# A change to a kernel

A Trainium2 kernel in raw Bass. Each change is traced through the code before it is run; then its result is given, and at the end why.

## The inputs

From the reference program:

~~~python
D_MODEL = 1024
BATCH = 1
SEQ = 1024
DEPTH = 1
DEC_BATCH = 8
DEC_SEQ = 8
PAST_LEN = 4096
PAGE_SIZE = 128
N_MEM = 256
D_CONV = 512
CONV_WIDTH = 31
N_HEADS = 8
HEAD_DIM = 64
D_ATT = N_HEADS * HEAD_DIM
N_IDX_HEADS = 8
IDX_DIM = 64
TOPK_MAX = 256
MEM_HEADS = 4
MEM_HEAD_DIM = 128
D_MEM = MEM_HEADS * MEM_HEAD_DIM
N_BRANCH = 3
D_FF = -(-8 * D_MODEL // (3 * 256)) * 256
Q_BLOCK = 128
EPS = 1e-6
NEG = -1e30
SPLITS = [2 * D_CONV, D_ATT, D_ATT, D_ATT, N_IDX_HEADS * IDX_DIM, IDX_DIM, N_IDX_HEADS, D_MEM, N_BRANCH * D_MODEL]
D_IN = sum(SPLITS)
kernel_name = 'hybrid_conv_dsa_mem_decoder_step'
_gather_rows = jax.vmap(lambda a, i: a[i])
_drawn_inputs = setup_inputs
def setup_inputs(seed: int = 0) -> dict:
    key = jax.random.key(seed)
    ks = jax.random.split(key, 32)
    f32 = jnp.float32
    n_pages = PAST_LEN // PAGE_SIZE
    n_used = DEC_BATCH * n_pages
    n_phys = n_used + max(1, n_used // 4)
    def nrm(k, shape, scale=1.0):
        return jax.random.normal(k, shape, f32) * scale
    def gain(k, shape):
        return 1.0 + 0.05 * jax.random.normal(k, shape, f32)
    page_table = jax.random.permutation(ks[0], n_phys)[:n_used].reshape(DEC_BATCH, n_pages).astype(jnp.int32)
    return {
        'x_prompt': nrm(ks[1], (BATCH, SEQ, D_MODEL)),
        'x_sample': nrm(ks[2], (DEC_BATCH, DEC_SEQ, D_MODEL)),
        'mem_prompt': nrm(ks[3], (BATCH, N_MEM, D_MODEL)),
        'cache_conv': nrm(ks[4], (DEPTH, DEC_BATCH, CONV_WIDTH - 1, D_CONV), 0.5),
        'cache_k': nrm(ks[5], (DEPTH, n_phys, PAGE_SIZE, N_HEADS, HEAD_DIM)),
        'cache_v': nrm(ks[6], (DEPTH, n_phys, PAGE_SIZE, N_HEADS, HEAD_DIM)),
        'cache_idx_k': nrm(ks[7], (DEPTH, n_phys, PAGE_SIZE, IDX_DIM)),
        'cache_mem_k': nrm(ks[8], (DEPTH, DEC_BATCH, N_MEM, MEM_HEADS, MEM_HEAD_DIM)),
        'cache_mem_v': nrm(ks[9], (DEPTH, DEC_BATCH, N_MEM, MEM_HEADS, MEM_HEAD_DIM)),
        'page_table': page_table,
        'g_mix': gain(ks[10], (DEPTH, D_MODEL)),
        'w_in': nrm(ks[11], (DEPTH, D_MODEL, D_IN), D_MODEL ** -0.5),
        'w_conv_dw': nrm(ks[12], (DEPTH, CONV_WIDTH, D_CONV), CONV_WIDTH ** -0.5),
        'b_conv_dw': nrm(ks[13], (DEPTH, D_CONV), 0.02),
        'g_conv_ln': gain(ks[14], (DEPTH, D_CONV)),
        'b_conv_ln': nrm(ks[15], (DEPTH, D_CONV), 0.02),
        'w_conv_out': nrm(ks[16], (DEPTH, D_CONV, D_MODEL), D_CONV ** -0.5),
        'w_att_out': nrm(ks[17], (DEPTH, D_ATT, D_MODEL), D_ATT ** -0.5),
        'g_mem': gain(ks[18], (DEPTH, D_MODEL)),
        'w_mem_kv': nrm(ks[19], (DEPTH, D_MODEL, 2 * D_MEM), D_MODEL ** -0.5),
        'w_mem_out': nrm(ks[20], (DEPTH, D_MEM, D_MODEL), D_MEM ** -0.5),
        'w_out': nrm(ks[21], (DEPTH, D_MODEL, D_MODEL), D_MODEL ** -0.5),
        'g_ffn': gain(ks[22], (DEPTH, D_MODEL)),
        'w_ffn_in': nrm(ks[23], (DEPTH, D_MODEL, 2 * D_FF), D_MODEL ** -0.5),
        'w_ffn_out': nrm(ks[24], (DEPTH, D_FF, D_MODEL), D_FF ** -0.5),
        'g_final': gain(ks[25], (D_MODEL,)),
    }
def setup_inputs(seed=0):
    import zlib
    import numpy as np
    out = dict(_drawn_inputs(seed))
    spreads = {}
    factors = {'b_conv_dw': 4.23, 'g_conv_ln': 2.88, 'b_conv_ln': 7.965}
    for name, (base, spread) in spreads.items():
        noise = np.random.default_rng([zlib.crc32(name.encode()), seed]).standard_normal(out[name].shape)
        drawn = base * np.exp(spread * noise) if base else spread * noise
        out[name] = __import__('jax').numpy.asarray(drawn.astype(out[name].dtype))
    for name, factor in factors.items():
        out[name] = (out[name] * factor).astype(out[name].dtype)
    return out
~~~

## The kernel

This version passes the check below. Parts that the changes do not touch are left out, as marked.

~~~python
from contextlib import ExitStack, contextmanager
import concourse.bass as bass
from concourse import mybir
F32 = mybir.dt.float32
F32R = mybir.dt.float32r
BF16 = mybir.dt.bfloat16
I32 = mybir.dt.int32
ALU = mybir.AluOpType
ACT = mybir.ActivationFunctionType
AX = mybir.AxisListType.X
P = 128
D = 1024
KD = D // P
NB3 = 3
SEQ = 1024
NSEQ, TDEC = 8, 8
NS = NSEQ * TDEC
NT = SEQ + NS
QB = SEQ // P
# ... lines 20 to 24 left out
HEADS, HD = 8, 64
DA = HEADS * HD
IDXD = 64
MH, MD = 4, 128
# ... lines 29 to 36 left out
NEG = -1e30
# ... lines 38 to 41 left out
Z_Q, Z_K, Z_QI, Z_C = 0, 4, 8, 12
# ... lines 43 to 69 left out
        self.eng, self.sem, self.n = eng, sem, 0
# ... lines 71 to 75 left out
    def __init__(self, m, name, src, dst, gain, chunks, spans, sq, rstd, banks, src_ready=None):
        self.m, self.src, self.dst, self.gain, self.chunks, self.spans = m, src, dst, gain, chunks, spans
        self.sq, self.rstd, self.banks, self.src_ready = sq, rstd, banks, src_ready
# ... lines 79 to 154 left out
class SplitGemm:
    def __init__(self, m, ctx, name, segments, kc):
        self.m, self.segments = m, segments
        def sb(n, dt):
            return ctx.enter_context(m.nc.sbuf_tensor(name + n, [P, 2, kc, P], dt))
# ... lines 160 to 251 left out
def stage_constants(nc, m):
# ... lines 253 to 255 left out
    with nc.Block() as block:
        @block.sync
        def _(sp):
            for t, (a, w) in enumerate(TOKEN_TILES):
                src = m.x_prompt[a:a + w, :] if a < SEQ else m.x_sample[:, :]
# ... lines 261 to 298 left out
def stage_inputs(nc, m):
    with ExitStack() as ctx:
# ... lines 301 to 307 left out
        with nc.Block() as block:
# ... lines 309 to 328 left out
            def evac(eng, copy, g, done):
                for t, (a, w) in enumerate(tiles):
                    eng.wait_ge(turned, 2 * t + g + 1)
                    bank = m.B[(2 * t + g) % 4][:, :].rearrange("p (k n) -> p k n", k=4)[:, :, 0:w]
                    copy(xT[:, 4 * g:4 * g + 4, a:a + w], bank).then_inc(done, 1)
# ... lines 334 to 345 left out
def project(nc, m, name, slab_of, n_iter, dst_chunk, per=4, spans=SPANS, src=None, dst=None):
    src = m.hT if src is None else src
    dst = m.z if dst is None else dst
# ... lines 349 to 353 left out
    with ExitStack() as ctx:
        ring = ctx.enter_context(nc.sbuf_tensor(name + "_ring", [P, per, KD, 2 * P], F32))
        with nc.Block() as block:
# ... lines 357 to 381 left out
            def evac(eng, copy, half):
                eng.sem_inc(empty[half], 1)
                with rounds(eng, 0, n_iter) as i:
                    for s in range(per):
                        for n, (a, w) in enumerate(spans):
                            eng.wait_ge(full[half], i * (per * ns) + (s * ns + n + 1))
# ... lines 388 to 390 left out
                eng.wait_ge(empty[half], n_iter * per * ns + 1)
# ... lines 392 to 397 left out
def stage_memory_kv(nc, m, mkvT, mkv):
    with ExitStack() as ctx:
        memx = ctx.enter_context(nc.sbuf_tensor("memx", [P, 2, D], F32))
        memT = ctx.enter_context(nc.sbuf_tensor("memT", [P, KD, NMEM], F32))
# ... lines 402 to 432 left out
        project(nc, m, "memkv", lambda q: wcols(m.w_mem_kv, q * 256, 256), 2, 0, per=2, spans=[(0, NMEM)],
                src=memT, dst=mkvT)
# ... lines 435 to 454 left out
def stage_memory_attention(nc, m, mkvT, mkv):
# ... lines 456 to 458 left out
    with ExitStack() as ctx:
        ck = ctx.enter_context(nc.sbuf_tensor("memc_k", [P, 2, 2, 512], F32))
        cv = ctx.enter_context(nc.sbuf_tensor("memc_v", [P, 2, 2, 512], F32))
        ckT = ctx.enter_context(nc.sbuf_tensor("memc_kT", [P, 4, NMEM], F32))
        prob = ctx.enter_context(nc.sbuf_tensor("mem_prob", [P, 2, MH, NMEM], F32))
        pT = ctx.enter_context(nc.sbuf_tensor("mem_probT", [P, MH, 2, P], F32))
        top = ctx.enter_context(nc.sbuf_tensor("mem_top", [P, 2, 4], F32))
        total = ctx.enter_context(nc.sbuf_tensor("mem_total", [P, 2, 4], F32))
# ... lines 467 to 471 left out
        with nc.Block() as block:
# ... lines 473 to 526 left out
            def _(dve):
                link = Link(dve, s_ch)
                def negmax(i):
                    a, w, s = tiles[i]
                    if s is not None:
                        dve.wait_ge(s_kT, s + 1)
                        for g in range(2):
                            cp = nc.vector.tensor_copy(ckT[:, 2 * g:2 * g + 2, :],
                                                       m.B[4 + g][:, :].rearrange("p (h n) -> p h n", h=2))
                        cp.then_inc(s_kTe, 1)
# ... lines 537 to 544 left out
                    nc.vector.tensor_scalar(top[0:w, i % 2, :], top[0:w, i % 2, :], -scale, None,
                                            ALU.mult).then_inc(s_neg, 1)
# ... lines 547 to 581 left out
def stage_conv(nc, m):
    UL = CW - 1
    with ExitStack() as ctx:
        u = ctx.enter_context(nc.sbuf_tensor("u_prompt", [P, KC, UL + SEQ], F32))
        us = ctx.enter_context(nc.sbuf_tensor("u_sample", [P, KC, NSEQ, UL + TDEC], F32))
# ... lines 587 to 589 left out
        s_zero = m.sem("u_zeroed")
# ... lines 591 to 593 left out
        with ExitStack() as ring_ctx:
# ... lines 595 to 599 left out
            with nc.Block() as block:
                @block.sync
                def _(sp):
# ... lines 603 to 612 left out
                    sp.dma_start(m.o_cs[:, 0:UL - TDEC, :], m.cache_conv[:, TDEC:UL, :]).then_inc(stored, 16)
                    sp.wait_ge(s_te, 5)
                    for s in range(NSEQ):
                        sp.dma_start(m.o_cs[s, UL - TDEC:UL, :], utok[s * TDEC:(s + 1) * TDEC, 1, :]).then_inc(stored, 16)
                    sp.dma_start(m.o_cp[:, :], utok[P - UL:P, 0, :]).then_inc(stored, 16)
                    sp.wait_ge(stored, 16 * (NSEQ + 2))
# ... lines 619 to 661 left out
                def _(dve):
                    nc.vector.memset(u[:, :, 0:UL], 0.0).then_inc(s_zero, 1)
# ... lines 664 to 666 left out
                    for g in range(2):
                        dve.wait_ge(s_t, g + 2)
                        for c in range(KC):
                            cp = nc.vector.tensor_copy(us[:, c, 4 * g:4 * g + 4, 0:UL],
                                                       m.B[7 - g][:, c * HR:(c + 1) * HR]
                                                       .rearrange("p (s r) -> p s r", s=4))
                        cp.then_inc(s_te, 1)
# ... lines 674 to 687 left out
                    for n in range(2):
                        dve.wait_ge(s_t, n + 4)
                        rows = P if n == 0 else NS
                        nc.vector.tensor_copy(utok[0:rows, n, :], m.B[6 + n][0:rows, :]).then_inc(s_te, 1)
                    dve.wait_ge(s_te, 5)
                    dve.wait_ge(s_zero, 1)
# ... lines 694 to 706 left out
        with nc.Block() as block:
# ... lines 708 to 720 left out
            def _(dve):
                for k in range(CW):
                    for c in range(KC):
                        if k >= 1:
                            dve.wait_ge(tap, 2 * ((k - 1) * KC + c + 1))
                        for dst, src in ((acc[:, c, 0:SEQ], u[:, c, k:k + SEQ]),
                                         (acc[:, c, SEQ:NT].rearrange("p (s t) -> p s t", s=NSEQ),
                                          us[:, c, :, k:k + TDEC])):
                            if k == 0:
                                nc.vector.tensor_scalar(dst, src, wdw[:, c, 0:1], m.bdw_sb[:, c:c + 1],
                                                        ALU.mult, ALU.add).then_inc(tap, 1)
                            else:
                                nc.vector.scalar_tensor_tensor(out=dst, in0=src, scalar=wdw[:, c, k:k + 1], in1=dst,
                                                               op0=ALU.mult, op1=ALU.add).then_inc(tap, 1)
# ... lines 735 to 784 left out
def stage_rows(nc, m):
    ntile = QB + 1
    tiles = [(t * P, P) for t in range(QB)] + [(SEQ, NS)]
    with ExitStack() as ctx:
# ... lines 789 to 795 left out
        with nc.Block() as block:
            @block.sync
            def _(sp):
                for a in (0, IDXD):
                    sp.dma_start(w[:, :, a:a + IDXD], wcols(m.w_in, O_KI, IDXD)).then_inc(w_in, 16)
                sp.dma_start(w[:, :, 2 * IDXD:], wcols(m.w_in, O_WI, HEADS)).then_inc(w_in, 16)
                sp.dma_start(m.branch_spill[:, S_C:S_C + KC, :], m.z[:, Z_C:Z_C + KC, :]).then_inc(stored, 16)
                for t, (a, n) in enumerate(tiles):
                    sp.wait_ge(s_kte, t + 1)
                    dst = m.o_kp[a:a + n, :] if a < SEQ else m.o_ks[:, :]
                    sp.dma_start(dst, krow[0:n, t % 2, :]).then_inc(k_out[t % 2], 16)
                    sp.wait_ge(s_kwe, t + 1)
                    dst = m.o_ip[a:a + n, :] if a < SEQ else m.o_is[:, :]
                    sp.dma_start(dst, m.kiw[0:n, t, 0:IDXD]).then_inc(stored, 16)
# ... lines 810 to 834 left out
            def _(act):
                for n, (a, cw) in enumerate(SPANS):
                    act.wait_ge(s_ki, n + 1)
                    nc.scalar.copy(m.kiT[:, a:a + cw], m.B[n][:, 0:cw]).then_inc(s_kie, 1)
                for t, (a, n) in enumerate(tiles):
# ... lines 840 to 842 left out
                    nc.scalar.copy(krow[0:n, t % 2, :], m.B[3 + t % 2][0:n, :]).then_inc(s_kte, 1)
                act.wait_ge(s_kie, 3)
            @block.vector
            def _(dve):
                for t, (a, n) in enumerate(tiles):
                    dve.wait_ge(s_kw, t + 1)
                    nc.vector.tensor_copy(m.kiw[0:n, t, :], m.B[7][0:n, 0:IDXD + HEADS]).then_inc(s_kwe, 1)
# ... lines 850 to 855 left out
MOFF = [P * b * (b + 1) // 2 for b in range(QB + 1)]
# ... lines 857 to 860 left out
NPAIR = NSEQ // 2
# ... lines 862 to 865 left out
def stage_prompt_scores(nc, m):
    def sl(b):
        return prompt_scores(m, b)
    with ExitStack() as c1:
        steps = [(b, h) for b in range(FB, QB) for h in range(HEADS)]
        s_dots, s_relu, s_acc, s_split = m.sem("pidx_dots"), m.sem("pidx_relu"), m.sem("pidx_acc"), m.sem("h_split")
        with nc.Block() as block:
# ... lines 873 to 904 left out
            def _(dve):
                for n, (b, h) in enumerate(steps):
# ... lines 907 to 909 left out
                    if h == 0:
                        nc.vector.tensor_scalar(sl(b), relu[:, n % 2, 0:L], w, None, ALU.mult).then_inc(s_acc, 1)
                    else:
                        dve.wait_ge(s_acc, n)
                        nc.vector.scalar_tensor_tensor(out=sl(b), in0=relu[:, n % 2, 0:L], scalar=w, in1=sl(b),
                                                       op0=ALU.mult, op1=ALU.add).then_inc(s_acc, 1)
# ... lines 916 to 920 left out
def stage_select(nc, m, sscore):
    def sl(b):
        return prompt_scores(m, b)
    with ExitStack() as ctx:
# ... lines 925 to 931 left out
        with nc.Block() as block:
# ... lines 933 to 956 left out
            def _(act):
                def evac_values(r, s, r0):
# ... lines 959 to 967 left out
                    act.dma_start(m.o_vp.rearrange("(t p) n -> p t n", p=P)[:, 4 * s:4 * s + 4, bass.ds(r * (2 * P), 2 * P)],
                                  gate[:, s, 0:SEQ].rearrange("p (t n) -> p t n", n=2 * P)).then_inc(gate_out[s], 16)
# ... lines 970 to 981 left out
                act.dma_start(m.o_vs[:, :], m.vsamp[:, :]).then_inc(vs_out, 16)
# ... lines 983 to 986 left out
            def _(dve):
                link = Link(dve, s_set)
                for b in range(FB):
                    if b:
                        nc.vector.memset(m.mask[:, MOFF[b]:MOFF[b] + P * b], 0.0)
                    cp = nc.vector.tensor_copy(m.mask[:, MOFF[b] + P * b:MOFF[b + 1]], m.trib[:, :])
# ... lines 993 to 1053 left out
def stage_prompt_attend(nc, m):
# ... lines 1055 to 1057 left out
    with ExitStack() as ctx:
        prob = ctx.enter_context(nc.sbuf_tensor("att_prob", [P, 3, SEQ], F32))
        pT = ctx.enter_context(nc.sbuf_tensor("att_probT", [P, 2, QB, P], F32))
        top = ctx.enter_context(nc.sbuf_tensor("att_top", [P, 2], F32))
        negtop = ctx.enter_context(nc.sbuf_tensor("att_negtop", [P, 2], F32))
        total = ctx.enter_context(nc.sbuf_tensor("att_total", [P, 2, HEADS], F32))
        outn = ctx.enter_context(nc.sbuf_tensor("att_out", [P, DA], F32))
# ... lines 1065 to 1068 left out
        s_pv, s_inv, s_on = m.sem("att_pv"), m.sem("att_inv"), m.sem("att_normed")
        s_ot, s_oe = m.sem("att_out_turned"), m.sem("att_out_placed")
        high = [sum(1 for (b, _) in steps[:n] if b >= 4) for n in range(ns + 1)]
        with nc.Block() as block:
# ... lines 1073 to 1078 left out
            def _(pe):
# ... lines 1080 to 1116 left out
                def turn_out(b):
                    pe.wait_ge(s_on, b + 1)
# ... lines 1119 to 1121 left out
                    mm.then_inc(s_ot, 1)
# ... lines 1123 to 1132 left out
            def _(dve):
# ... lines 1134 to 1153 left out
                def finish(b):
                    dve.wait_ge(s_pv, 8 * (b + 1))
                    nc.vector.reciprocal(total[:, b % 2, :], total[:, b % 2, :]).then_inc(s_inv, 1)
                    dve.wait_ge(s_inv, b + 1)
                    if b >= 1:
                        dve.wait_ge(s_ot, b)
                    nc.vector.tensor_tensor(outn[:, :].rearrange("p (h d) -> p h d", h=HEADS),
                                            m.B[6 + b % 2][:, :].rearrange("p (h d) -> p h d", h=HEADS),
                                            total[:, b % 2, :].unsqueeze(2).to_broadcast([P, HEADS, HD]),
                                            ALU.mult).then_inc(s_on, 1)
                    dve.wait_ge(s_ot, b + 1)
# ... lines 1165 to 1175 left out
            def _(act):
# ... lines 1177 to 1184 left out
                for n in range(ns + 2):
                    if n >= 2:
                        low_half(n - 2)
                    if n < ns:
# ... lines 1189 to 1192 left out
                        if h == 0 and b >= 2:
                            act.wait_ge(s_on, b - 1)
                        base = 1024 * (n % 2)
                        nc.scalar.activation(prob[:, n % 3, 0:P * (b + 1)], m.BB[:, base:base + P * (b + 1)], ACT.Exp,
                                             bias=negtop[:, n % 2:n % 2 + 1], scale=scale,
                                             accum_out=total[:, b % 2, h:h + 1]).then_inc(s_exp, 1)
PPC = 4
NC2 = NPAGE // (2 * PPC)
def stage_sample_setup(nc, m):
    s_set, s_tr = m.sem("samp_setup"), m.sem("samp_spread_turned")
    with nc.Block() as block:
        @block.vector
        def _(dve):
            link = Link(dve, s_set)
            link(nc.vector.memset(m.q_idx[:, :, :], 0.0))
            for par in range(2):
                for h in range(HEADS):
                    o = (h % 2) * 64
                    src = m.z[o:o + 64, Z_QI + h // 2, SEQ:NT].rearrange("p (i a t) -> p i a t", a=2, t=TDEC)
                    nc.vector.tensor_copy(m.q_idx[par * 64:par * 64 + 64, :, par * 64 + h * TDEC:
                                                  par * 64 + (h + 1) * TDEC], src[:, :, par, :])
            spread = m.ident[0:64, 0:64].rearrange("p (g t) -> p g t", t=TDEC).unsqueeze(2).to_broadcast([64, 8, HEADS, TDEC])
            link(nc.vector.tensor_copy(m.spreadf[0:64, :].rearrange("p (g h t) -> p g h t", h=HEADS, t=TDEC), spread))
            dve.wait_ge(s_tr, 1)
            link(nc.vector.tensor_tensor(m.wpick[:, :, :], m.B[1][:, 0:NPAIR * HEADS].rearrange("p (i h) -> p i h", h=HEADS),
                                         m.headmask[:, :].unsqueeze(1).to_broadcast([P, NPAIR, HEADS]), ALU.mult))
            link(nc.vector.tensor_reduce(m.wcol[:, :], m.wpick[:, :, :], AX, ALU.add))
            for i in range(NPAIR):
                w = nc.vector.tensor_scalar(m.w_sel[:, i, :], m.B[0][:, i * 64:(i + 1) * 64], m.wcol[:, i:i + 1], None,
                                            ALU.mult)
            link(w)
        @block.tensor
        def _(pe):
            pe.wait_ge(s_set, 2)
            for i in range(NPAIR):
                mm = nc.tensor.transpose(m.B[0][:, i * 64:(i + 1) * 64], m.spreadf[0:64, i * P:(i + 1) * P],
                                         m.ident[0:64, 0:64])
                mm = nc.tensor.matmul(m.B[1][:, i * HEADS:(i + 1) * HEADS], m.spreadf[0:64, i * P:(i + 1) * P],
                                      m.kiw[0:NS, QB, IDXD:], start=True, stop=True)
            mm.then_inc(s_tr, 1)
def stage_sample_operands(nc, m):
    s_set = m.sem("samp_operands")
    with nc.Block() as block:
        @block.vector
        def _(dve):
# ... lines 1238 to 1251 stand in the diff
        NSL = 4
        page = ctx.enter_context(nc.sbuf_tensor("ik_page", [P, NSL, PPC, 2, IDXD], F32))
        kT = ctx.enter_context(nc.sbuf_tensor("ik_T", [P, 2, 512], F32))
        relu = ctx.enter_context(nc.sbuf_tensor("ik_relu", [P, 2, 512], F32))
        page_in = [[m.sem(f"ik_page_in_{e}{i}") for i in range(NSL)] for e in ("sync", "gpsimd", "scalar")]
        s_free, s_kev = m.sem("ik_page_free"), m.sem("ik_T_ready")
        s_dots, s_relu, s_ws = m.sem("ik_dots"), m.sem("ik_relu_s"), m.sem("ik_wsum")
        s_hev = [m.sem(f"ik_half_evac{i}") for i in range(2)]
        s_end = m.sem("ik_end")
        NQ = 2 * NPAIR
        with nc.Block() as block:
            def load_page(eng, arrived, r, q, g, par):
                hf, i = q // NPAIR, q % NPAIR
                at = r * PPC + ((2 * i + par) * NPAGE + hf * NC2 * PPC + g)
                phys = eng.value_load(m.pages[0:1, bass.ds(at, 1)], min_val=0, max_val=NPHYS - 1)
                eng.dma_start(page[:, q % NSL, g, par, :].rearrange("p (a d) -> p a d", a=1),
                              m.cache_idx_k[bass.ds(phys, 1)].rearrange("a p d -> p a d")).then_inc(arrived[q % NSL], 16)
            def load_pages(eng, par):
                with eng.Fori(0, NC2) as r:
                    for q in range(NQ):
                        eng.wait_ge(s_free, r * NQ + (q + 1))
# ... lines 1273 to 1281 left out
            def _(pe):
# ... lines 1283 to 1296 left out
                def wsum(r, q):
                    hf, i = q // NPAIR, q % NPAIR
                    pe.wait_ge(s_relu, r * NQ + (q + 3))
                    if i == 0:
                        pe.wait_ge(s_hev[hf], r + 1)
# ... lines 1302 to 1314 left out
                for i in range(NPAIR):
# ... lines 1316 to 1319 left out
                    nc.tensor.matmul(m.B[5][64:128, 0:NS], m.w_sel[:, i, :], relu[:, i % 2, 0:NS],
                                     start=(i == 0), stop=(i == NPAIR - 1)).then_inc(s_ws, 1)
# ... lines 1322 to 1343 left out
            def _(dve):
                nc.vector.memset(score[0:64, HALF:SW], NEG).then_inc(s_end, 1)
                for s, free in ((s_free, NSL), (s_kev, 2), (s_dots, 2), (s_relu, 2), (s_ws, 2), (s_hev[0], 1), (s_hev[1], 1)):
                    dve.sem_inc(s, free)
                with dve.Fori(0, NC2) as r:
                    for q in range(NQ):
# ... lines 1350 to 1352 left out
                        if q in (NPAIR + 1, NQ - 1):
                            hf = int(q == NQ - 1)
                            dve.wait_ge(s_ws, r * NQ + (NPAIR * hf + NPAIR + 2))
                            nc.vector.tensor_copy(score[hf * 64:hf * 64 + 64, bass.ds(r * 512, 512)],
                                                  m.B[4 + hf][hf * 64:hf * 64 + 64, :]).then_inc(s_hev[hf], 1)
                dve.wait_ge(s_ws, NC2 * NQ + NPAIR + 2)
                nc.vector.tensor_tensor(score[64:128, HALF:SW], m.B[5][64:128, 0:NS], m.newmask[64:128, :], ALU.add
                                        ).then_inc(s_end, 1)
                dve.wait_ge(s_end, 2)
def stage_sample_attend(nc, m):
    scale = HD ** -0.5
    NCH = 2 * NC2
# ... lines 1365 to 1376 stand in the diff
        k_in = [m.sem(f"k_page_in{i}") for i in range(NKP)]
        v_in = [m.sem(f"v_page_in{i}") for i in range(NVP)]
# ... lines 1379 to 1385 stand in the diff
        branches_in = m.sem("branches_back")
        with nc.Block() as block:
            def page_number(eng, r, i, par, hf, g):
                at = r * PPC + ((2 * i + par) * NPAGE + hf * NC2 * PPC + g)
                return eng.value_load(m.pages[0:1, bass.ds(at, 1)], min_val=0, max_val=NPHYS - 1)
            def load_values(eng, i, par):
                with eng.Fori(0, NCH) as r:
                    for k in range(PPC):
                        g = 2 * k + par
                        eng.wait_ge(s_vfree, r * NVP + (i * NCH * NVP + g + 1))
                        phys = eng.value_load(m.pages[0:1, bass.ds(r * PPC + ((2 * i + par) * NPAGE + k), 1)],
                                              min_val=0, max_val=NPHYS - 1)
                        eng.dma_start(vp[:, g, :].rearrange("p (a d) -> p a d", a=1),
# ... lines 1399 to 1401 left out
            def _(sp):
                sp.dma_start(m.z_back[:, :, :], m.branch_spill[:, :, :]).then_inc(branches_in, 16)
                for i in range(NPAIR):
                    with sp.Fori(0, NC2) as r:
                        for g in range(NG):
                            hf, par, pg = g // 8, g // 4 % 2, g % 4
                            sp.wait_ge(s_kfree, r * NG + (i * NC2 * NG + g + 1))
                            phys = page_number(sp, r, i, par, hf, pg)
# ... lines 1410 to 1419 left out
            def _(pe):
                def turn(r, i, gr):
                    for pg in range(4):
# ... lines 1423 to 1426 left out
                        for j in range(4):
                            mm = nc.tensor.transpose(m.B[pg][:, j * P:(j + 1) * P], kp[:, g % NKP, j * P:(j + 1) * P],
                                                     m.ident[:, :])
                        mm.then_inc(s_kfree, 1)
                def qk(r, i, gr):
                    hf, par = gr // 2, gr % 2
                    if par == 0:
                        pe.wait_ge(s_sev, r * 2 + (i * (NCH + 1) + hf + 1))
                        nc.tensor.matmul(m.B[4 + hf][:, :], m.spreadb[:, hf, i * P:(i + 1) * P],
                                         m.smask[:, bass.ds(r * 512, 512)], start=True, stop=False,
                                         skip_group_check=True)
# ... lines 1438 to 1445 stand in the diff
                        for gr in range(5):
                            if gr < 4:
                                turn(r, i, gr)
                            if gr >= 1:
                                qk(r, i, gr - 1)
                    pe.wait_ge(s_sev, (i + 1) * (NCH + 1))
                    nc.tensor.matmul(m.B[4][:, 0:NS], m.spreadb[:, 1, i * P:(i + 1) * P], m.smask[:, HALF:SW],
# ... lines 1453 to 1460 stand in the diff
                    for e in s_kev:
                        pe.wait_ge(e, (i + 1) * NC2 * NG // 2 + 2)
# ... lines 1463 to 1469 stand in the diff
                                                         m.ident[:, :])
                        else:
                            mm = nc.tensor.transpose(m.B[c % 2][0:NS, 0:P], S[c][:, 0:NS], m.ident[:, :])
# ... lines 1473 to 1495 stand in the diff
                            turn_p(c)
                        if c >= 1:
                            pv(c - 1)
# ... lines 1499 to 1507 stand in the diff
                for pg in (odd, 2 + odd):
                    g = gr * 4 + pg
                    eng.wait_ge(s_kfree, r * NG + (i * NC2 * NG + g + 1 + NKP))
                    copy(KT[par][:, :, pg * P:(pg + 1) * P], m.B[pg][:, :].rearrange("p (j n) -> p j n", j=4)
                         ).then_inc(s_kev[odd], 1)
            @block.scalar
            def _(act):
                for i in range(NPAIR):
                    if i:
                        act.wait_ge(s_pt, i * (NCH + 1))
                        act.wait_ge(s_pv, i)
                    with act.Fori(0, NC2) as r:
                        for gr in range(5):
                            if gr < 4:
                                key_evac(act, nc.scalar.copy, r, i, gr, 0)
                            if gr in (2, 4):
                                hf = gr // 2 - 1
                                act.wait_ge(s_qk, r * 4 + (i * NC2 * 4 + 2 * hf + 4))
                                nc.scalar.copy(m.z[:, bass.ds(r + (Z_K + hf * NC2), 1), 0:512],
                                               m.B[4 + hf][:, :].rearrange("p (a n) -> p a n", a=1)).then_inc(s_sev, 1)
                    act.wait_ge(s_chunk, i + 1)
                    nc.scalar.copy(S[NCH][:, 0:NS], m.B[4][:, 0:NS]).then_inc(s_sev, 1)
                    act.wait_ge(s_neg, i + 1)
                    act.wait_ge(s_sev, (i + 1) * (NCH + 1) + 2)
# ... lines 1532 to 1550 stand in the diff
                            if gr < 4:
                                key_evac(dve, nc.vector.tensor_copy, r, i, gr, 1)
                            if gr in (2, 4):
                                hf = gr // 2 - 1
                                dve.wait_ge(s_sev, r * 2 + (i * (NCH + 1) + hf + 3))
                                nc.vector.tensor_reduce(top[:, bass.ds(r + hf * NC2, 1)],
                                                        m.z[:, bass.ds(r + (Z_K + hf * NC2), 1), 0:512], AX, ALU.max
                                                        ).then_inc(s_max, 1)
                    dve.wait_ge(s_sev, (i + 1) * (NCH + 1) + 2)
                    nc.vector.tensor_reduce(top[:, NCH:NCH + 1], S[NCH][:, 0:NS], AX, ALU.max).then_inc(s_max, 1)
                    dve.wait_ge(s_max, (i + 1) * (NCH + 1) + 2)
                    if i:
                        dve.wait_ge(s_exp, i)
# ... lines 1564 to 1579 stand in the diff
    branches = ((m.w_conv_out, m.z_back[:, S_C:S_C + KC, :]), (m.w_att_out, m.z[:, Z_Q:Z_Q + 4, :]),
                (m.w_mem_out, m.z_back[:, S_OM:S_OM + MH, :]))
    U = 2 * NB3
    NR = KD // 2
    with ExitStack() as ctx:
        ring = ctx.enter_context(nc.sbuf_tensor("merge_ring", [P, U, 4, P], F32))
        gate = ctx.enter_context(nc.sbuf_tensor("merge_gate", [P, 2, NT], F32))
        total = ctx.enter_context(nc.sbuf_tensor("merge_total", [P, 1, NT], F32))
# ... lines 1588 to 1593 left out
        with nc.Block() as block:
# ... lines 1595 to 1609 left out
            def _(pe):
                with pe.Fori(0, NR) as r:
                    for s in range(U):
                        src = branches[s % NB3][1]
# ... lines 1614 to 1621 left out
            def _(dve):
                for sem, free in ((s_full, 3 * U), (s_prod, 6), (s_sum, 2), (s_lo, 1)):
                    dve.sem_inc(sem, free)
                with dve.Fori(0, NR) as r:
                    for s in range(U):
# ... lines 1627 to 1629 left out
                        for n, (a, w) in enumerate(SPANS):
                            dve.wait_ge(s_full, r * (3 * U) + (3 * s + n + 1 + 3 * U))
                            g = gate[:, s % 2, a:a + w]
                            nc.vector.tensor_tensor(total[:, 0, a:a + w] if s % NB3 == 0 else g,
                                                    m.B[3 * (s % 2) + n][:, 0:w], g, ALU.mult).then_inc(s_prod, 1)
# ... lines 1635 to 1640 left out
            def _(act):
                with act.Fori(0, NR) as r:
                    for j in range(2):
                        act.wait_ge(s_sum, r * 4 + (2 * j + 4))
                        nc.scalar.copy(m.a_hi[:, bass.ds(r * 2 + j, 1), :], total[:, :, :]).then_inc(s_hi, 1)
# ... lines 1646 to 1754 left out
def stage_output(nc, m):
    tiles = [(t * P, P) for t in range(QB)] + [(SEQ, NS)]
    with ExitStack() as ctx:
# ... lines 1758 to 1763 left out
        with nc.Block() as block:
# ... lines 1765 to 1776 left out
            def evac(eng, copy, g):
                for t, (a, w) in enumerate(tiles):
                    eng.wait_ge(turned, 2 * t + g + 1)
                    if t >= 3:
                        eng.wait_ge(stored[t % 3], 16 * (t // 3))
                    copy(y[0:w, t % 3, g * 512:(g + 1) * 512], m.B[2 * (t % 2) + g][0:w, :]).then_inc(ev[g], 1)
# ... lines 1783 to 1791 left out
            def _(sp):
                for t, (a, w) in enumerate(tiles):
                    for e in ev:
                        sp.wait_ge(e, t + 1)
                    dst = m.o_yp[a:a + w, :] if a < SEQ else m.o_ys[:, :]
                    sp.dma_start(dst, y[0:w, t % 3, :]).then_inc(stored[t % 3], 16)
                for i in range(3):
                    sp.wait_ge(stored[i], 16 * 3)
def build(nc, io):
    with ExitStack() as ctx:
        m = Memory(nc, io)
        in_phase = []
        def sem(name):
            in_phase.append(nc.alloc_semaphore(name))
            return in_phase[-1]
# ... lines 1807 to 1811 left out
        m.sem = sem
        def sb(name, shape, dt=F32, c=ctx, side="left"):
            return c.enter_context(nc.sbuf_tensor(name, shape, dt, side=side))
        m.BB = ctx.enter_context(nc.psum_tensor("banks", [P, 8 * 512], F32))
        m.B = [m.BB[:, b * 512:(b + 1) * 512] for b in range(8)]
        m.ident, m.ones, m.tri = sb("ident", [P, P]), sb("ones", [P, P]), sb("tri", [P, P])
# ... lines 1818 to 1830 left out
        m.vsamp = sb("vsamp", [NS, DA], c=c_ki)
# ... lines 1832 to 1849 left out
        with ExitStack() as c:
            m.a_hi = sb("h_hi", [P, KD, NT], F32R, c=c, side="right")
            m.a_lo = sb("h_lo", [P, KD, NT], F32R, c=c, side="right")
# ... lines 1853 to 1855 left out
            with ExitStack() as c2:
                m.q_idx = sb("q_idx", [P, NPAIR, P], c=c2)
                m.spreadf = sb("spreadf", [P, NPAIR * P], c=c2)
                m.w_sel = sb("w_sel", [P, NPAIR, NS], c=c2)
                stage_sample_setup(nc, m)
                stage_sample_score(nc, m, sscore)
            end_phase()
            m.smask = sb("smask", [P, SW], BF16, c=c_mask)
            c_pmask = c_mask.enter_context(ExitStack())
            m.mask = sb("mask", [P, MOFF[QB]], BF16, c=c_pmask)
            stage_select(nc, m, sscore)
        stage_prompt_attend(nc, m)
        c_pmask.close()
# ... lines 1869 to 1875 stand in the diff
            stage_sample_attend(nc, m)
        end_phase()
        c_mask.close()
        c_ki.close()
        m.a_hi, m.a_lo = sb("a_hi", [P, KD, NT], F32R), sb("a_lo", [P, KD, NT], F32R)
        stage_merge(nc, m)
        c_z.close()
        m.x2 = sb("x2", [P, KD, NT])
# ... lines 1884 to 1887 left out
def kernel(**inputs):
# ... lines 1889 to 1892 left out
    shapes = {
        "x_prompt": (SEQ, D), "x_sample": (NS, D), "mem_prompt": (NMEM, D), "cache_conv": (NSEQ, CW - 1, DC),
        "cache_k": (NPHYS, PAGE, DA), "cache_v": (NPHYS, PAGE, DA), "cache_idx_k": (NPHYS, PAGE, IDXD),
# ... lines 1896 to 1922 left out
~~~

## The check

Each version is built for the chip and then run in the instruction-level simulator with its race detector on. The run must end, and the outputs must be finite and agree with the reference within bounds. A version can fail by a data race, a semaphore race, a deadlock, NaN or inf, wrong values, a read of memory that it has not written, or a refusal by the build. The simulator fills memory that was never written with NaN and refuses most reads of bytes that still belong to an earlier tile. The race detector takes semaphore waits and drains, with what follows from them, as order. Queue order serves between TensorE's matmuls and transposes, except in the row-tile case below; on another engine it does not order a compute instruction's write after an earlier compute instruction's read, whatever the distance. It also counts as data races, when nothing orders them, two engines on one PSUM bank and 32-partition quadrant, reads included; two matmuls from different row tiles of one tiling mode into one bank and quadrant; and two Pool instructions in which different Q7 cores both read or both write the same 16 partitions, the cores being counted from each operand's start partition. A wait on an engine's compute instruction covers its earlier compute instructions. Most reads of SBUF or PSUM bytes last written under another tensor's name are refused, padding included.

## Change 1, to the kernel above

~~~diff
--- before.py
+++ after.py
@@ -1238,14 +1238,23 @@
             link = Link(dve, s_set)
             nc.vector.memset(m.spreadb[:, :, :], 0.0)
             link(nc.vector.memset(m.q_bd[:, :, :, :], 0.0))
-            for h in range(HEADS):
-                o = (h % 2) * 64
-                src = m.z[o:o + 64, Z_Q + h // 2, SEQ:NT].rearrange("p (s t) -> p s t", t=TDEC)
-                nc.vector.tensor_copy(m.q_bd[o:o + 64, :, h // 2, h * TDEC:(h + 1) * TDEC], src)
+            for odd in range(2):
+                o = odd * 64
+                for par in range(2):
+                    col = par * 2 * TDEC + odd * TDEC
+                    src = m.z[o:o + 64, Z_Q:Z_Q + 4, SEQ:NT].rearrange("p j (i a t) -> p j i a t", a=2, t=TDEC)
+                    dst = m.q_bd[:, :, :, :].rearrange("p (i a) j n -> p j i a n", a=2)
+                    for j in range(4):
+                        nc.vector.tensor_copy(dst[o:o + 64, j, :, par, col:col + TDEC], src[:, j, :, par, :])
             for a in (0, 64):
-                spread = m.ident[a:a + 64, a:a + 64].rearrange("p (g t) -> p g t", t=TDEC).unsqueeze(2)
-                w = nc.vector.tensor_scalar(m.spreadb[a:a + 64, a // 64, :].rearrange("p (g h t) -> p g h t", h=HEADS, t=TDEC),
-                                            spread.to_broadcast([64, 8, HEADS, TDEC]), -NEG, None, ALU.mult)
+                spread = m.ident[a:a + 64, a:a + 64].rearrange("p (i a t) -> p i a t", a=2, t=TDEC)
+                rows = m.spreadb[a:a + 64, a // 64, :].rearrange("p (i j n) -> p i j n", j=4, n=4 * TDEC)
+                for par in range(2):
+                    for odd in range(2):
+                        col = par * 2 * TDEC + odd * TDEC
+                        w = nc.vector.tensor_scalar(rows[:, :, :, col:col + TDEC],
+                                                    spread[:, :, par, :].unsqueeze(2).to_broadcast([64, NPAIR, 4, TDEC]),
+                                                    -NEG, None, ALU.mult)
             link(w)
 def stage_sample_score(nc, m, score):
     with ExitStack() as ctx:
@@ -1365,12 +1374,12 @@
     S = [m.z[:, Z_K + c, 0:512] for c in range(NCH + 1)]
     SS = m.z[:, Z_K:Z_K + NCH, 0:512]
     KT = [m.z[:, Z_K + 4 * par:Z_K + 4 * par + 4, 512:SEQ] for par in range(2)]
-    PT = [m.z[:, Z_K + 9, 512:SEQ], m.z[:, Z_K + 10, 512:SEQ]]
     NKP, NVP = 16, 8
     with ExitStack() as ctx:
         vp = ctx.enter_context(nc.sbuf_tensor("v_page", [P, NVP, DA], F32))
         kp = ctx.enter_context(nc.sbuf_tensor("k_page", [P, NKP, DA], F32))
-        outn = ctx.enter_context(nc.sbuf_tensor("satt_out", [P, DA], F32))
+        pT = ctx.enter_context(nc.sbuf_tensor("satt_probT", [P, 2, 2, 4 * P], F32))
+        outn = ctx.enter_context(nc.sbuf_tensor("satt_out", [P, P], F32))
         top = ctx.enter_context(nc.sbuf_tensor("satt_top", [P, NCH + 1], F32))
         negtop = ctx.enter_context(nc.sbuf_tensor("satt_negtop", [P, 2], F32))
         total = ctx.enter_context(nc.sbuf_tensor("satt_total", [P, 2], F32))
@@ -1379,7 +1388,8 @@
         s_kfree, s_kev = m.sem("k_page_turned"), [m.sem("kT_evac_act"), m.sem("kT_evac_dve")]
         s_qk, s_chunk = m.sem("satt_qk"), m.sem("satt_chunk")
         s_sev, s_max, s_neg, s_exp = m.sem("satt_s_evac"), m.sem("satt_max"), m.sem("satt_neg"), m.sem("satt_exp")
-        s_pt, s_pte = m.sem("satt_pT"), m.sem("satt_pT_evac")
+        s_pt, s_pte = m.sem("satt_pT"), [m.sem("satt_pT_even"), m.sem("satt_pT_odd")]
+        s_zero = m.sem("satt_pT_zeroed")
         s_vfree, s_pv = m.sem("v_page_used"), m.sem("satt_pv")
         s_on, s_ot, s_oe, s_ch = m.sem("satt_normed"), m.sem("satt_out_turned"), m.sem("satt_placed"), m.sem("satt_chain")
         NG = 16
@@ -1438,8 +1448,8 @@
                     for e in s_kev:
                         pe.wait_ge(e, r * (NG // 2) + (i * NC2 * NG // 2 + gr * 2 + 4))
                     for j in range(4):
-                        mm = nc.tensor.matmul(m.B[4 + hf][par * 64:par * 64 + 64, :], m.q_bd[:, 2 * i + par, j, :],
-                                              KT[par][:, j, :], start=False, stop=(j == 3), skip_group_check=True)
+                        mm = nc.tensor.matmul(m.B[4 + hf][32 * j:32 * j + 32, :], m.q_bd[:, 2 * i + par, j, :],
+                                              KT[par][:, j, :], start=False, stop=True, skip_group_check=True)
                     mm.then_inc(s_qk, 1)
                 for i in range(NPAIR):
                     with pe.Fori(0, NC2) as r:
@@ -1453,8 +1463,8 @@
                                      start=True, stop=False, skip_group_check=True)
                     for par in range(2):
                         for j in range(4):
-                            mm = nc.tensor.matmul(m.B[4][par * 64:par * 64 + 64, 0:NS], m.q_bd[:, 2 * i + par, j, :],
-                                                  m.z[:, Z_K + j, SEQ:NT], start=False, stop=(j == 3),
+                            mm = nc.tensor.matmul(m.B[4][32 * j:32 * j + 32, 0:NS], m.q_bd[:, 2 * i + par, j, :],
+                                                  m.z[:, Z_K + j, SEQ:NT], start=False, stop=True,
                                                   skip_group_check=True)
                     mm.then_inc(s_chunk, 1)
                     pe.wait_ge(s_exp, i + 1)
@@ -1463,7 +1473,8 @@
                     def turn_p(c):
                         n = i * (NCH + 1) + c
                         if c >= 2:
-                            pe.wait_ge(s_pte, n - 1)
+                            for e in s_pte:
+                                pe.wait_ge(e, n - 1)
                         if c < NCH:
                             for k in range(4):
                                 mm = nc.tensor.transpose(m.B[c % 2][:, k * P:(k + 1) * P], S[c][:, k * P:(k + 1) * P],
@@ -1473,23 +1484,28 @@
                         mm.then_inc(s_pt, 1)
                     def pv(c):
                         n = i * (NCH + 1) + c
-                        pe.wait_ge(s_pte, n + 1)
+                        for e in s_pte:
+                            pe.wait_ge(e, n + 1)
                         if c == 0 and i:
                             pe.wait_ge(s_on, i)
                         if c < NCH:
                             for k in range(4):
                                 for par in range(2):
                                     pe.wait_ge(v_in[k * 2 + par], 16 * (i * NCH + c + 1))
-                                    mm = nc.tensor.matmul(m.B[6][par * 64:par * 64 + 64, :],
-                                                          PT[c % 2][:, k * P + par * 64:k * P + par * 64 + 64],
-                                                          vp[:, k * 2 + par, :], start=(c == 0 and k == 0), stop=False,
-                                                          skip_group_check=True)
+                                    for j in range(4):
+                                        mm = nc.tensor.matmul(m.B[6][32 * j:32 * j + 32, 0:P],
+                                                              pT[:, c % 2, par, k * P + 32 * j:k * P + 32 * j + 32],
+                                                              vp[:, k * 2 + par, j * P:(j + 1) * P],
+                                                              start=(c == 0 and k == 0 and par == 0), stop=False,
+                                                              skip_group_check=True)
                                     mm.then_inc(s_vfree, 1)
                         else:
                             for par in range(2):
-                                mm = nc.tensor.matmul(m.B[6][par * 64:par * 64 + 64, :],
-                                                      PT[c % 2][0:NS, par * 64:par * 64 + 64], m.vsamp[0:NS, :],
-                                                      start=False, stop=True, skip_group_check=True)
+                                for j in range(4):
+                                    mm = nc.tensor.matmul(m.B[6][32 * j:32 * j + 32, 0:P],
+                                                          pT[0:NS, c % 2, par, 32 * j:32 * j + 32],
+                                                          m.vsamp[0:NS, j * P:(j + 1) * P], start=False,
+                                                          stop=(par == 1), skip_group_check=True)
                             mm.then_inc(s_pv, 1)
                     for c in range(NCH + 2):
                         if c <= NCH:
@@ -1499,9 +1515,18 @@
                     pe.wait_ge(s_on, i + 1)
                     if i:
                         pe.wait_ge(s_oe, i)
-                    for j in range(4):
-                        mm = nc.tensor.transpose(m.B[7][:, j * P:(j + 1) * P], outn[:, j * P:(j + 1) * P], m.ident[:, :])
-                    mm.then_inc(s_ot, 1)
+                    nc.tensor.transpose(m.B[7][:, 0:P], outn[:, :], m.ident[:, :]).then_inc(s_ot, 1)
+            def prob_evac(eng, copy, i, par):
+                for c in range(NCH + 1):
+                    n = i * (NCH + 1) + c
+                    eng.wait_ge(s_pt, n + 1)
+                    if c >= 2:
+                        eng.wait_ge(s_vfree, (i * NCH + c) * NVP)
+                    rows, blocks = (P, 16) if c < NCH else (NS, 4)
+                    cols = slice(par * 2 * TDEC, (par + 1) * 2 * TDEC)
+                    copy(pT[0:rows, c % 2, par, 0:blocks * 32].rearrange("p (b n) -> p b n", n=32)[:, :, cols],
+                         m.B[c % 2][0:rows, 0:blocks * 32].rearrange("p (b n) -> p b n", n=32)[:, :, cols]
+                         ).then_inc(s_pte[par], 1)
             def key_evac(eng, copy, r, i, gr, odd):
                 par = gr % 2
                 eng.wait_ge(s_qk, r * 4 + (i * NC2 * 4 + gr + 1))
@@ -1532,19 +1557,17 @@
                     nc.scalar.activation(SS, SS, ACT.Exp, bias=negtop[:, 0:1], scale=scale, accum_out=total[:, 0:1])
                     nc.scalar.activation(S[NCH][:, 0:NS], S[NCH][:, 0:NS], ACT.Exp, bias=negtop[:, 0:1], scale=scale,
                                          accum_out=total[:, 1:2]).then_inc(s_exp, 1)
-                    for c in range(0, NCH + 1):
-                        n = i * (NCH + 1) + c
-                        act.wait_ge(s_pt, n + 1)
-                        if c >= 2 and c - 2 < NCH:
-                            act.wait_ge(s_vfree, (i * NCH + c) * NVP)
-                        rows, cols = (P, 512) if c < NCH else (NS, P)
-                        nc.scalar.copy(PT[c % 2][0:rows, 0:cols], m.B[c % 2][0:rows, 0:cols]).then_inc(s_pte, 1)
+                    if i == 0:
+                        act.wait_ge(s_zero, 1)
+                    prob_evac(act, nc.scalar.copy, i, 0)
             @block.vector
             def _(dve):
                 link = Link(dve, s_ch)
                 for s, free in ((s_kfree, NKP), (s_vfree, NVP), (s_kev[0], 2), (s_kev[1], 2), (s_qk, 2), (s_sev, 2),
                                 (s_max, 2)):
                     dve.sem_inc(s, free)
+                nc.vector.memset(pT[:, :, :, :], 0.0).then_inc(s_zero, 1)
+                dve.wait_ge(s_zero, 1)
                 for i in range(NPAIR):
                     with dve.Fori(0, NC2) as r:
                         for gr in range(5):
@@ -1564,16 +1587,17 @@
                     link(nc.vector.tensor_reduce(negtop[:, 1:2], top[:, :], AX, ALU.max))
                     nc.vector.tensor_scalar(negtop[:, 0:1], negtop[:, 1:2], -scale, None, ALU.mult).then_inc(s_neg, 1)
                     dve.wait_ge(s_exp, i + 1)
+                    prob_evac(dve, nc.vector.tensor_copy, i, 1)
                     dve.wait_ge(s_pv, i + 1)
                     link(nc.vector.tensor_tensor(total[:, 0:1], total[:, 0:1], total[:, 1:2], ALU.add))
                     link(nc.vector.reciprocal(total[:, 0:1], total[:, 0:1]))
-                    nc.vector.tensor_scalar(outn[:, :], m.B[6][:, :], total[:, 0:1], None, ALU.mult).then_inc(s_on, 1)
+                    nc.vector.tensor_scalar(outn[:, :], m.B[6][:, 0:P], total[:, 0:1], None, ALU.mult).then_inc(s_on, 1)
                     dve.wait_ge(s_ot, i + 1)
-                    for h in range(HEADS):
-                        o, j = (h % 2) * 64, h // 2
-                        src = m.B[7][o:o + 64, j * P:(j + 1) * P].rearrange("p (a h t) -> p a h t", a=2, t=TDEC)
-                        dst = m.z[o:o + 64, Z_Q + j, SEQ + 2 * i * TDEC:SEQ + 2 * (i + 1) * TDEC]
-                        cp = nc.vector.tensor_copy(dst.rearrange("p (a t) -> p a t", a=2), src[:, :, h, :])
+                    for odd in range(2):
+                        o = odd * 64
+                        src = m.B[7][o:o + 64, 0:P].rearrange("p (j a h t) -> p j a h t", a=2, h=2, t=TDEC)
+                        dst = m.z[o:o + 64, Z_Q:Z_Q + 4, SEQ + 2 * i * TDEC:SEQ + 2 * (i + 1) * TDEC]
+                        cp = nc.vector.tensor_copy(dst.rearrange("p j (a t) -> p j a t", a=2), src[:, :, :, odd, :])
                     cp.then_inc(s_oe, 1)
                 dve.wait_ge(s_oe, NPAIR)
 def stage_merge(nc, m):
@@ -1869,7 +1893,7 @@
         end_phase()
         with ExitStack() as c:
             m.spreadb = sb("spreadb", [P, 2, NPAIR * P], BF16, c=c)
-            m.q_bd = sb("q_bd", [P, NSEQ, 4, NS], c=c)
+            m.q_bd = sb("q_bd", [P, NSEQ, 4, 4 * TDEC], c=c)
             stage_sample_operands(nc, m)
             c_back = c_z.enter_context(ExitStack())
             m.z_back = sb("z_back", [P, 8, NT], c=c_back, side="right")
~~~

### Trace

1. Hunks in order, no judgement.
- Operands: `q_bd` shrinks to [P, 8, 4, 32] and is filled per (odd, par, j). `spreadb` columns are re-laid as (i, j, par, odd, t).
- Attend buffers: `PT` in `m.z` is dropped, `pT` [P, 2, 2, 512] is added, and `outn` becomes [P, P].
- Semaphores: `s_pte` becomes a pair and `s_zero` is new.
- QK: output rows of banks 4 and 5 go to `32 * j`, with `stop=True`.
- `turn_p` and `pv`: wait on both `s_pte`; PV writes bank 6 at `32 * j`, columns 0:P.
- Output turn: one transpose into bank 7.
- `prob_evac`: new, called on ACT with par 0 and on DVE with par 1, reading banks 0 and 1.
- DVE: memset of `pT`, and a regrouped placement of outputs into `m.z`.
- `build`: the `q_bd` shape.

2. Row layout. A score row is now 32j + 16·par + 8·odd + t. For par = 1, odd = 1, `col = par * 2 * TDEC + odd * TDEC` = 24, so columns 24:32 of 32 are written. `dst[o:o + 64, j, :, par, col:col + TDEC]` has shape [64, 4, 8], and so does `src[:, j, :, par, :]`. Start partitions 0 and 64 match on both sides. Other columns keep the zeros of the linked memset. For `spreadb`, `rows[:, :, :, col:col+8]` is [64, 4, 4, 8] and the spread broadcast is [64, 4, 1, 8] widened to [64, 4, 4, 8]. Row g·8 + t with g = 2i + par reaches column i·128 + 32j + 16·par + 8·odd + t, which agrees with `q_bd`.

3. Do the two sequences disturb each other in QK? At par = 0 the mask matmul with `start=True` covers all 128 rows of bank 4 + hf. The par = 0 matmuls then add to 32-row quadrant j; the columns of par 1 in `q_bd[:, 2i, j, :]` are zero, so those rows receive 0. Par 1 adds its own rows next, with `start=False`. The earlier `stop=True` matters only if it changes bits: the Trainium skill's PSUM page says `last_mm` behaves as flag 0 with no observable effect, and `skip_group_check=True` stands on the lines. Values hold. The output starts 0, 32, 64 and 96 are legal column tiles under the TensorE page.

4. Does PV accumulate correctly? `start=(c == 0 and k == 0 and par == 0)` is true for four matmuls, j = 0..3, each in its own quadrant of bank 6. The clear covers bank × quadrants written, so no j clears another's bits. Par = 1, k = 0 then accumulates. For the last chunk, K is 64 rows at partition 0 only, so there are no two row tiles of one mode. Row (j, par, odd, t) gets 128 columns for heads 2j and 2j + 1; its proper half is at odd·64.

5. Output turn: bank 7 column 32j + 16a + 8·odd + t, partition odd·64 + d. `src[:, :, :, odd, :]` is [64, 4, 2, 8], equal to the destination view. The values agree.

6. `pT` first use. The DVE memset increments `s_zero`, DVE waits for it itself, and ACT waits at i == 0 before `prob_evac`. PE reads come after both `s_pte` waits. `prob_evac` writes only 16 of each 32 columns, leaving the rest zero. For c = 8, rows 0:64 and 4 blocks of slot 0 are written, and PV reads `pT[0:NS, 0, par, 32j:32j+32]`, inside what exists.

7. Slot reuse and counts. `s_vfree` begins at 8 from `dve.sem_inc`. Each chunk with c < NCH adds 8, by the last j of each (k, par). For i = 0, c = 2 the wait is 16: chunk 0 done. For i = 0, c = 8 it is 64: chunks 0 to 6 done, which frees slot 0 after c = 6. For i = 1, c = 2 it is 80 = 8 + 72: nine chunks, so i = 1's chunk 0 is done. Slot 0's last use in the previous i is closed by `s_pv`, waited on by ACT through `act.wait_ge(s_pv, i)` and by DVE through `dve.wait_ge(s_pv, i + 1)`.

8. Deadlock? PE turns chunks 0 and 1; `turn_p` at c = 2 needs n - 1 = 1 on each `s_pte`. Both engines reach chunk 0 after `s_exp` without needing one another. DVE now evacuates before `dve.wait_ge(s_pv, i + 1)`, so that wait is met. Bank reuse by PE is closed: the transpose of chunk 2 into bank 0 follows both evacuations of chunk 0.

9. Are the two evacuating engines ordered against each other on PSUM? Take i = 0, c = 0. ACT executes `eng.wait_ge(s_pt, 1)` and then copies from `m.B[0][0:128, 0:512]`, columns 0:16 of every 32. DVE executes the same `eng.wait_ge(s_pt, 1)` and copies from the same bank 0, partitions 0:128, columns 16:32 of every 32. Both touch bank 0 in quadrants 0 to 3.
ACT increments only `s_pte[0]` and DVE only `s_pte[1]`; neither waits on the other's. Before that, ACT passes `s_zero`, long done, and DVE passes `s_exp`, which ACT's own activation raised. Those order the earlier work, not the two copies. For c = 2 both wait on `s_vfree` ≥ 16 and `s_pt` ≥ 3, again the same conditions. For c = 8 both read bank 0, rows 0:64.
Disjoint columns do not help: the PSUM page reports the ScalarE-read against VectorE-read pairing on one bank × quadrant as a collision, disjoint columns included, and the check counts reads. Contrast `key_evac`, where `for pg in (odd, 2 + odd)` gives the engines different banks. So this is an unordered PSUM bank conflict at every chunk.

10. Anything earlier? The new SBUF views use up to three free dimensions with partitions in dim 0, and no GpSimd or DMA operand touches PSUM. Space: `pT` adds 8 KiB, `q_bd` gives back 4 KiB and `outn` 1.5 KiB; the total cannot be formed from the printed lines. The memset of `pT` precedes all its readers. Nothing printed suggests a refusal.

11. Weighing. The arithmetic of the new layout, the zeros of `pT`, the counts and the accumulation bits all hold. The fault is in `prob_evac`: ACT and DVE are released by the same `s_pt` count and both read `m.B[c % 2]` over the same quadrants, with no wait between them on any schedule. The forecast is that the race detector will report a bank conflict between ScalarE and VectorE in the sample attend stage, first at i = 0, c = 0.

Verdict before the run: it fails with a data race (chance of passing: 4 in 100).

### Result

The version failed with a data race.

~~~text
PsumBankConflict: PSUM bank conflict (core 0): Activation READ(banks) and the earlier DVE READ(banks) both use PSUM bank 0, partitions 0-31, and nothing orders them: the earlier instruction is DVE instruction #1430 and engine Activation is only synchronized with DVE instructions through #1429.
Prior Instruction I-13711 : DVE TensorCopy wait:S[satt_pT]>=1 out=[dt.float32@satt_probT_set+528:[[2048, 128], [32, 16], [1, 16]]] in=[dt.float32@banks_set+16:[[4096, 128], [32, 16], [1, 16]]]  update:S[satt_pT_odd]++1
Current Instruction I-13251 : ACT TensorCopy wait:S[satt_pT]>=1 out=[dt.float32@satt_probT_set:[[2048, 128], [32, 16], [1, 16]]] in=[dt.float32@banks_set:[[4096, 128], [32, 16], [1, 16]]]  update:S[satt_pT_even]++1
~~~

## Trying a fix

Step 9 found it: DVE #1430 and the Activation copy, both released by `satt_pT` >= 1, read bank 0, partitions 0-31, unordered. `prob_evac` lacks a wait between its callers. DVE should wait for ACT's `s_pte[0]` count of the same chunk, preserving the split by `par`.

~~~diff
--- before.py
+++ after.py
@@ -1523,4 +1523,6 @@
                     if c >= 2:
                         eng.wait_ge(s_vfree, (i * NCH + c) * NVP)
+                    if par:
+                        eng.wait_ge(s_pte[0], n + 1)
                     rows, blocks = (P, 16) if c < NCH else (NS, 4)
                     cols = slice(par * 2 * TDEC, (par + 1) * 2 * TDEC)
~~~

ACT raises `s_pte[0]` once per chunk, so n + 1 orders DVE's read behind ACT's. The next use of that bank follows PE's waits on both counts. No cycle arises: ACT's copy needs only PE and the earlier memset. Neither a buffer nor an increment is added. The remaining risk is a fault in the new layout, or a build limit, that this conflict hid. Chance of passing: 88 in 100.

The patched version passed the check.

The patched version passed, so the conflict is gone and no later fault showed; it was not run on a chip. The patch cures the fault by ordering DVE's read behind ACT's. It gives up the overlap of one chunk's two copies and keeps the split by `par`. "ACT's copy needs only PE" is too narrow: from c = 2 PE waits on DVE's `s_pte[1]` for chunk c - 2; being earlier, it closes no cycle.

## Why change 1 failed

The check's rule is that two engines on one PSUM bank and 32-partition quadrant need an order between them, reads included. Before the change ACT alone made these copies, so no such pair existed.

A chip would be harmed if the copies overlap, which is likely as one increment releases both. The Trainium skill's PSUM page measures a ScalarE read against a VectorE read on one bank and quadrant as `PSUM_COLLISION`, disjoint columns included, with mostly wrong data. Not run on a chip.

The trace in hindsight. The forecast was right, and step 9 decided it, down to the first pair of copies. Recounted, these hold: row 32j + 16·par + 8·odd + t; waits of 16, 64 and 80 on `s_vfree`; 8 KiB for `pT` against 4 and 1.5 KiB given back. The result settles step 10's doubt on space, since the build ended and the run began. The values of the failing version were not run to the end. The patched version keeps its operand layout, its QK and PV rows and all its counts, and adds one wait; its pass supports steps 2 to 8.

To carry over. When a PSUM evacuation by one engine is split between ScalarE and VectorE, check that the split goes by bank or quadrant, or that waits order the two: copies of different columns of one bank and quadrant, released by the same semaphore count with nothing else to order them, count as a conflict even if both only read.
